# Bounds-checked expert gathers and scatter-adds that skip padding rows, with a one-time clear of the gather buffers

A Trainium2 kernel in raw Bass, reviewed for correctness before it was run.

## The reference

~~~python
import math
import jax, jax.numpy as jnp
from jax import lax
import numpy as np
D_MODEL = 1024
BATCH = 1
SEQ = 1024
DEPTH = 1
PLE_DIM = 256
BRANCH_WIDTH = D_MODEL // 2
HEAD_DIM = 128
RET_HEADS = BRANCH_WIDTH // HEAD_DIM
GDN_HEADS = BRANCH_WIDTH // HEAD_DIM
LRU_WIDTH = BRANCH_WIDTH
LRU_BLOCKS = 8
LRU_C = 8.0
CONV_WIDTH = 4
CHUNK = 64
N_BRANCHES = 3
ROPE_BASE = 10000.0
N_EXPERTS = 64
TOP_K = 8
N_GROUPS = 8
TOPK_GROUPS = 4
EXPERT_FF = 256
SHARED_FF = 256
ROUTED_SCALE = 2.5
MOE_BLOCK = 256
LN_EPS = 1e-5
DN_ALPHA = (2 * DEPTH) ** 0.25
DN_BETA = (8 * DEPTH) ** -0.25
IN_SPLITS = (BRANCH_WIDTH, BRANCH_WIDTH, BRANCH_WIDTH, BRANCH_WIDTH,
             3 * BRANCH_WIDTH, BRANCH_WIDTH, GDN_HEADS, GDN_HEADS,
             LRU_WIDTH, LRU_WIDTH,
             N_BRANCHES * D_MODEL)
D_IN = sum(IN_SPLITS)
kernel_name = 'hybrid_ret_gdn_rglru_moe_deepnorm'
def layer_norm(x, g, b):
    xf = x.astype(jnp.float32)
    mu = xf.mean(-1, keepdims=True)
    var = jnp.square(xf - mu).mean(-1, keepdims=True)
    return ((xf - mu) * lax.rsqrt(var + LN_EPS) * g + b).astype(x.dtype)
def causal_dwconv(x, w):
    c = x.shape[-1]
    return lax.conv_general_dilated(x, w[:, None, :].astype(x.dtype), window_strides=(1,),
                                    padding=[(w.shape[0] - 1, 0)],
                                    dimension_numbers=('NWC', 'WIO', 'NWC'), feature_group_count=c)
def to_chunks(t):
    b, s, h, d = t.shape
    return t.reshape(b, s // CHUNK, CHUNK, h, d).transpose(0, 3, 1, 2, 4)
def from_chunks(t):
    b, h, n, c, d = t.shape
    return t.transpose(0, 2, 3, 1, 4).reshape(b, n * c, h, d)
def rotary(x):
    s, d = x.shape[1], x.shape[-1]
    inv_freq = ROPE_BASE ** (-jnp.linspace(0.0, 1.0, d // 2, dtype=jnp.float32))
    ang = jnp.arange(s, dtype=jnp.float32)[:, None] * inv_freq[None, :]
    cos = jnp.cos(ang)[None, :, None, :]
    sin = jnp.sin(ang)[None, :, None, :]
    x1, x2 = x[..., : d // 2], x[..., d // 2:]
    return jnp.concatenate([x1 * cos - x2 * sin, x2 * cos + x1 * sin], axis=-1)
def l2norm(x):
    return x * lax.rsqrt(jnp.sum(x * x, axis=-1, keepdims=True) + 1e-6)
def retention(q, k, v):
    b, s, h, dk = q.shape
    log_gamma = jnp.log1p(-jnp.exp2(-5.0 - jnp.arange(h, dtype=jnp.float32)))
    q = rotary(q)
    k = rotary(k) * (dk ** -0.5)
    qc, kc, vc = to_chunks(q), to_chunks(k), to_chunks(v)
    pos = jnp.arange(CHUNK, dtype=jnp.float32)
    diff = pos[:, None] - pos[None, :]
    causal = diff >= 0
    intra_decay = jnp.where(causal, jnp.exp(log_gamma[:, None, None] * jnp.where(causal, diff, 0.0)), 0.0)
    scores = jnp.einsum('bhncd,bhnmd->bhncm', qc, kc) * intra_decay[None, :, None]
    o_intra = jnp.einsum('bhncm,bhnmv->bhncv', scores, vc)
    q_decay = jnp.exp(log_gamma[:, None] * (pos + 1.0))[None, :, :, None]
    k_decay = jnp.exp(log_gamma[:, None] * (CHUNK - 1.0 - pos))[None, :, :, None]
    chunk_decay = jnp.exp(log_gamma * CHUNK)[None, :, None, None]
    def step(state, xs):
        q_n, k_n, v_n = xs
        o_n = jnp.einsum('bhcd,bhdv->bhcv', q_n * q_decay, state)
        state = state * chunk_decay + jnp.einsum('bhcd,bhcv->bhdv', k_n * k_decay, v_n)
        return state, o_n
    state0 = jnp.zeros((b, h, dk, v.shape[-1]), jnp.float32)
    _, o_inter = lax.scan(step, state0, (jnp.moveaxis(qc, 2, 0), jnp.moveaxis(kc, 2, 0), jnp.moveaxis(vc, 2, 0)))
    return from_chunks(o_intra + jnp.moveaxis(o_inter, 0, 2))
def gated_delta_rule(q, k, v, beta, log_alpha):
    b, s, h, dk = q.shape
    q = q * (dk ** -0.5)
    qc, kc, vc = to_chunks(q), to_chunks(k), to_chunks(v)
    bc = to_chunks(beta[..., None])[..., 0]
    gc = jnp.cumsum(to_chunks(log_alpha[..., None])[..., 0], axis=-1)
    lower = jnp.tril(jnp.ones((CHUNK, CHUNK), bool))
    strict = jnp.tril(jnp.ones((CHUNK, CHUNK), bool), -1)
    gdiff = gc[..., :, None] - gc[..., None, :]
    decay = jnp.where(lower, jnp.exp(jnp.where(lower, gdiff, 0.0)), 0.0)
    kb = kc * bc[..., None]
    a_strict = jnp.where(strict, jnp.einsum('bhncd,bhnmd->bhncm', kb, kc) * decay, 0.0)
    t_mat = a_strict + jnp.eye(CHUNK, dtype=jnp.float32)
    u = lax.linalg.triangular_solve(t_mat, vc * bc[..., None], left_side=True, lower=True, unit_diagonal=True)
    w = lax.linalg.triangular_solve(t_mat, kb * jnp.exp(gc)[..., None], left_side=True, lower=True, unit_diagonal=True)
    qk = jnp.einsum('bhncd,bhnmd->bhncm', qc, kc) * decay
    q_dec = qc * jnp.exp(gc)[..., None]
    k_dec = kc * jnp.exp(gc[..., -1:] - gc)[..., None]
    g_last = jnp.exp(gc[..., -1])[..., None, None]
    def step(state, xs):
        u_n, w_n, qk_n, qd_n, kd_n, gl_n = xs
        v_new = u_n - jnp.einsum('bhcd,bhdv->bhcv', w_n, state)
        o_n = jnp.einsum('bhcd,bhdv->bhcv', qd_n, state) + jnp.einsum('bhcm,bhmv->bhcv', qk_n, v_new)
        state = state * gl_n + jnp.einsum('bhcd,bhcv->bhdv', kd_n, v_new)
        return state, o_n
    xs = (jnp.moveaxis(u, 2, 0), jnp.moveaxis(w, 2, 0), jnp.moveaxis(qk, 2, 0),
          jnp.moveaxis(q_dec, 2, 0), jnp.moveaxis(k_dec, 2, 0), jnp.moveaxis(g_last, 2, 0))
    state0 = jnp.zeros((b, h, dk, v.shape[-1]), jnp.float32)
    _, o = lax.scan(step, state0, xs)
    return from_chunks(jnp.moveaxis(o, 0, 2))
def rg_lru(x, w_r, b_r, w_i, b_i, lam):
    b, s, wdt = x.shape
    xb = x.reshape(b, s, LRU_BLOCKS, wdt // LRU_BLOCKS)
    r = jax.nn.sigmoid(jnp.einsum('bsgi,gij->bsgj', xb, w_r.astype(jnp.float32)).reshape(b, s, wdt) + b_r)
    i = jax.nn.sigmoid(jnp.einsum('bsgi,gij->bsgj', xb, w_i.astype(jnp.float32)).reshape(b, s, wdt) + b_i)
    log_a = -LRU_C * r * jax.nn.softplus(-lam.astype(jnp.float32))
    a = jnp.exp(log_a)
    gated_in = jnp.sqrt(-jnp.expm1(2.0 * log_a)) * (i * x)
    def combine(left, right):
        a1, h1 = left
        a2, h2 = right
        return a1 * a2, a2 * h1 + h2
    _, h = lax.associative_scan(combine, (a, gated_in), axis=1)
    return h
def hybrid_mixer(h, w_in, b_in, ret_norm_g, ret_norm_b, gdn_conv_w, gdn_a_log, gdn_dt_bias, gdn_norm_g,
                 lru_conv_w, lru_conv_b, lru_w_r, lru_b_r, lru_w_i, lru_b_i, lru_lambda, w_branch, w_out):
    b, s, d = h.shape
    f32 = jnp.float32
    split_at = [int(c) for c in np.cumsum(IN_SPLITS)[:-1]]
    (rq, rk, rv, rg, gqkv, gg, gb, ga, lx, lg, mg) = jnp.split(h @ w_in + b_in, split_at, axis=-1)
    o_ret = retention(rq.astype(f32).reshape(b, s, RET_HEADS, HEAD_DIM),
                      rk.astype(f32).reshape(b, s, RET_HEADS, HEAD_DIM),
                      rv.astype(f32).reshape(b, s, RET_HEADS, HEAD_DIM))
    mu = o_ret.mean(-1, keepdims=True)
    var = jnp.square(o_ret - mu).mean(-1, keepdims=True)
    o_ret = ((o_ret - mu) * lax.rsqrt(var + LN_EPS)).reshape(b, s, BRANCH_WIDTH) * ret_norm_g + ret_norm_b
    y_ret = jax.nn.silu(rg.astype(f32)) * o_ret
    qkv = jax.nn.silu(causal_dwconv(gqkv, gdn_conv_w)).astype(f32)
    gq, gk, gv = jnp.split(qkv, 3, axis=-1)
    q = l2norm(gq.reshape(b, s, GDN_HEADS, HEAD_DIM))
    k = l2norm(gk.reshape(b, s, GDN_HEADS, HEAD_DIM))
    v = gv.reshape(b, s, GDN_HEADS, HEAD_DIM)
    beta = jax.nn.sigmoid(gb.astype(f32))
    log_alpha = -jnp.exp(gdn_a_log.astype(f32)) * jax.nn.softplus(ga.astype(f32) + gdn_dt_bias)
    o_gdn = gated_delta_rule(q, k, v, beta, log_alpha)
    o_gdn = o_gdn * lax.rsqrt(jnp.mean(o_gdn * o_gdn, axis=-1, keepdims=True) + 1e-6) * gdn_norm_g
    y_gdn = (o_gdn * jax.nn.silu(gg.astype(f32).reshape(b, s, GDN_HEADS, HEAD_DIM))).reshape(b, s, BRANCH_WIDTH)
    xc = (causal_dwconv(lx, lru_conv_w) + lru_conv_b).astype(f32)
    y_lru = jax.nn.gelu(lg.astype(f32)) * rg_lru(xc, lru_w_r, lru_b_r, lru_w_i, lru_b_i, lru_lambda)
    branches = jnp.stack([y_ret, y_gdn, y_lru], axis=2).astype(h.dtype)
    branches = jnp.einsum('bsnw,nwd->bsnd', branches, w_branch)
    gates = jax.nn.sigmoid(mg.reshape(b, s, N_BRANCHES, d))
    return jnp.sum(gates * branches, axis=2) @ w_out
def swiglu(x, w_gu, w_down):
    gate, up = jnp.split(x @ w_gu, 2, axis=-1)
    return (jax.nn.silu(gate) * up) @ w_down
def routed_experts(xt, eidx, gw, w_gu, w_down):
    n, d = xt.shape
    e = w_gu.shape[0]
    k = eidx.shape[1]
    a = n * k
    flat_e = eidx.reshape(-1)
    flat_t = jnp.repeat(jnp.arange(n, dtype=jnp.int32), k)
    flat_w = gw.reshape(-1).astype(xt.dtype)
    order = jnp.argsort(flat_e)
    se = flat_e[order]
    counts = jnp.zeros((e,), jnp.int32).at[flat_e].add(1)
    starts = jnp.cumsum(counts) - counts
    padded = (counts + MOE_BLOCK - 1) // MOE_BLOCK * MOE_BLOCK
    pends = jnp.cumsum(padded)
    pstarts = pends - padded
    dest = pstarts[se] + jnp.arange(a, dtype=jnp.int32) - starts[se]
    n_blocks = -(-a // MOE_BLOCK) + e
    rows = n_blocks * MOE_BLOCK
    row_tok = jnp.full((rows,), n, jnp.int32).at[dest].set(flat_t[order])
    row_w = jnp.zeros((rows,), xt.dtype).at[dest].set(flat_w[order])
    blk_start = jnp.arange(n_blocks, dtype=jnp.int32) * MOE_BLOCK
    blk_e = jnp.minimum(jnp.searchsorted(pends, blk_start, side='right'), e - 1).astype(jnp.int32)
    x_pad = jnp.concatenate([xt, jnp.zeros((1, d), xt.dtype)], axis=0)
    def block(acc, inp):
        tok, wt, ex = inp
        y = swiglu(x_pad[tok], w_gu[ex], w_down[ex])
        return acc.at[tok].add((y * wt[:, None]).astype(acc.dtype)), None
    out, _ = lax.scan(block, jnp.zeros((n + 1, d), xt.dtype),
                      (row_tok.reshape(n_blocks, MOE_BLOCK), row_w.reshape(n_blocks, MOE_BLOCK), blk_e))
    return out[:n]
def moe(x, router_w, router_b, exp_w_gu, exp_w_down, sh_w_gu, sh_w_down):
    b, s, d = x.shape
    xt = x.reshape(b * s, d)
    n = xt.shape[0]
    scores = jax.nn.sigmoid((xt @ router_w).astype(jnp.float32))
    sel = scores + router_b.astype(jnp.float32)
    grp_score = lax.top_k(sel.reshape(n, N_GROUPS, N_EXPERTS // N_GROUPS), 2)[0].sum(-1)
    _, gidx = lax.top_k(grp_score, TOPK_GROUPS)
    gmask = jax.nn.one_hot(gidx, N_GROUPS, dtype=jnp.float32).sum(1) > 0
    emask = jnp.repeat(gmask, N_EXPERTS // N_GROUPS, axis=1)
    _, eidx = lax.top_k(jnp.where(emask, sel, -jnp.inf), TOP_K)
    gw = jnp.take_along_axis(scores, eidx, axis=1)
    gw = gw / jnp.sum(gw, axis=-1, keepdims=True) * ROUTED_SCALE
    routed = routed_experts(xt, eidx, gw, exp_w_gu, exp_w_down)
    shared = swiglu(xt, sh_w_gu, sh_w_down)
    return (routed + shared).reshape(b, s, d)
def setup_inputs(seed: int = 0) -> dict:
    key = jax.random.key(seed)
    ks = iter(jax.random.split(key, 40))
    L, D, W, H = DEPTH, D_MODEL, BRANCH_WIDTH, GDN_HEADS
    nrm = lambda shape, scale: jax.random.normal(next(ks), shape, jnp.float32) * scale
    gain = lambda shape: 1.0 + nrm(shape, 0.02)
    dt = jnp.exp(jax.random.uniform(next(ks), (L, H), jnp.float32, math.log(0.001), math.log(0.1)))
    a0 = jax.random.uniform(next(ks), (L, LRU_WIDTH), jnp.float32, 0.9, 0.999)
    a_base = a0 ** (1.0 / LRU_C)
    return {
        'x': nrm((BATCH, SEQ, D), 1.0),
        'p': nrm((DEPTH, BATCH, SEQ, PLE_DIM), 1.0),
        'ln_in_g': gain((D,)),
        'ln_in_b': nrm((D,), 0.02),
        'w_in': nrm((L, D, D_IN), D ** -0.5),
        'b_in': nrm((L, D_IN), 0.02),
        'ret_norm_g': gain((L, W)),
        'ret_norm_b': nrm((L, W), 0.02),
        'gdn_conv_w': nrm((L, CONV_WIDTH, 3 * W), CONV_WIDTH ** -0.5),
        'gdn_a_log': jnp.log(jax.random.uniform(next(ks), (L, H), jnp.float32, 1.0, 16.0)),
        'gdn_dt_bias': dt + jnp.log(-jnp.expm1(-dt)),
        'gdn_norm_g': gain((L, HEAD_DIM)),
        'lru_conv_w': nrm((L, CONV_WIDTH, LRU_WIDTH), CONV_WIDTH ** -0.5),
        'lru_conv_b': nrm((L, LRU_WIDTH), 0.02),
        'lru_w_r': nrm((L, LRU_BLOCKS, LRU_WIDTH // LRU_BLOCKS, LRU_WIDTH // LRU_BLOCKS), (LRU_WIDTH // LRU_BLOCKS) ** -0.5),
        'lru_b_r': nrm((L, LRU_WIDTH), 0.02),
        'lru_w_i': nrm((L, LRU_BLOCKS, LRU_WIDTH // LRU_BLOCKS, LRU_WIDTH // LRU_BLOCKS), (LRU_WIDTH // LRU_BLOCKS) ** -0.5),
        'lru_b_i': nrm((L, LRU_WIDTH), 0.02),
        'lru_lambda': jnp.log(a_base) - jnp.log1p(-a_base),
        'w_branch': nrm((L, N_BRANCHES, W, D), W ** -0.5),
        'w_out': nrm((L, D, D), D ** -0.5 * DN_BETA),
        'ln1_g': gain((L, D)),
        'ln1_b': nrm((L, D), 0.02),
        'router_w': nrm((L, D, N_EXPERTS), D ** -0.5),
        'router_b': nrm((L, N_EXPERTS), 0.01),
        'exp_w_gu': nrm((L, N_EXPERTS, D, 2 * EXPERT_FF), D ** -0.5),
        'exp_w_down': nrm((L, N_EXPERTS, EXPERT_FF, D), EXPERT_FF ** -0.5 * DN_BETA),
        'sh_w_gu': nrm((L, D, 2 * SHARED_FF), D ** -0.5),
        'sh_w_down': nrm((L, SHARED_FF, D), SHARED_FF ** -0.5 * DN_BETA),
        'ple_w_e': nrm((L, PLE_DIM, D), PLE_DIM ** -0.5 * DN_BETA),
        'ple_w_g': nrm((L, D, D), D ** -0.5),
        'ple_b_g': nrm((L, D), 0.02),
        'ln2_g': gain((L, D)),
        'ln2_b': nrm((L, D), 0.02),
    }
def reference(x, p, ln_in_g, ln_in_b, w_in, b_in, ret_norm_g, ret_norm_b, gdn_conv_w, gdn_a_log, gdn_dt_bias,
              gdn_norm_g, lru_conv_w, lru_conv_b, lru_w_r, lru_b_r, lru_w_i, lru_b_i, lru_lambda, w_branch, w_out,
              ln1_g, ln1_b, router_w, router_b, exp_w_gu, exp_w_down, sh_w_gu, sh_w_down, ple_w_e, ple_w_g,
              ple_b_g, ln2_g, ln2_b):
    h = layer_norm(x, ln_in_g, ln_in_b)
    for l in range(DEPTH):
        mix = hybrid_mixer(h, w_in[l], b_in[l], ret_norm_g[l], ret_norm_b[l], gdn_conv_w[l], gdn_a_log[l],
                           gdn_dt_bias[l], gdn_norm_g[l], lru_conv_w[l], lru_conv_b[l], lru_w_r[l], lru_b_r[l],
                           lru_w_i[l], lru_b_i[l], lru_lambda[l], w_branch[l], w_out[l])
        h = layer_norm(DN_ALPHA * h + mix, ln1_g[l], ln1_b[l])
        ffn = moe(h, router_w[l], router_b[l], exp_w_gu[l], exp_w_down[l], sh_w_gu[l], sh_w_down[l])
        ple = jax.nn.sigmoid(h @ ple_w_g[l] + ple_b_g[l]) * (p[l].astype(h.dtype) @ ple_w_e[l])
        h = layer_norm(DN_ALPHA * h + ffn + ple, ln2_g[l], ln2_b[l])
    return h
_drawn_inputs = setup_inputs
def setup_inputs(seed=0):
    import zlib
    import numpy as np
    out = dict(_drawn_inputs(seed))
    spreads = {}
    factors = {'ret_norm_g': 3.495,
     'ret_norm_b': 3.008,
     'gdn_norm_g': 3.996,
     'lru_b_r': 28.074,
     'lru_b_i': 27.242,
     'ple_b_g': 30.666,
     'ln2_g': 7.539,
     'ln2_b': 7.802}
    for name, (base, spread) in spreads.items():
        noise = np.random.default_rng([zlib.crc32(name.encode()), seed]).standard_normal(out[name].shape)
        drawn = base * np.exp(spread * noise) if base else spread * noise
        out[name] = __import__('jax').numpy.asarray(drawn.astype(out[name].dtype))
    for name, factor in factors.items():
        out[name] = (out[name] * factor).astype(out[name].dtype)
    return out
~~~

## The kernel before

This version passed the check below.

Parts that the change does not touch are left out, as marked.

~~~python
import math
from contextlib import ExitStack
import numpy as np
import concourse.bass as bass
from concourse import mybir
F32 = mybir.dt.float32
I32 = mybir.dt.int32
ALU = mybir.AluOpType
ACT = mybir.ActivationFunctionType
AX = mybir.AxisListType
P = 128
SEQ = 1024
D = 1024
NT = SEQ // P
KD = D // P
W = 512
H = 4
CH = W // P
HALF = 512
HP = P // 2
NE = 64
FF = 256
OVB = NE
NBLK = 2 * NE + OVB
RING = 5
PADR = 2 * P
QD = D // 4
QC = QD // 32
SLOTS_AT = 9
TOPK = 8
NG = 8
GS = NE // NG
PLE = 256
LEVELS = 7
LN_EPS = 1e-5
ALPHA = 2.0 ** 0.25
LRU_C = 8.0
ROUTED_SCALE = 2.5
C_RQ, C_RK, C_RV, C_RG = 0, W, 2 * W, 3 * W
C_QKV = 4 * W
C_GG = C_QKV + 3 * W
C_BA = C_GG + W
C_LX = C_BA + 2 * H
C_LG = C_LX + W
C_MG = C_LG + W
COLS = {}
# ... lines 47 to 54 left out
N_COLS = _col_plan()
CONSTS = {}
def rank_rows(r):
    for last, rows in ((2, 216), (4, 192), (8, 176), (16, 168), (24, 152), (32, 144), (36, 136)):
        if r < last:
            return rows
    return P
def place_order():
# ... lines 63 to 68 left out
PLACES = place_order()
# ... lines 70 to 79 left out
N_CONSTS = _const_plan()
GAMMA = [1.0 - 2.0 ** (-5 - h) for h in range(H)]
# ... lines 82 to 121 left out
ARENA = 53000
def build(nc, a, out):
    ctx = ExitStack()
    with ctx:
        stage_sems = []
        def sem(name):
            stage_sems.append(nc.alloc_semaphore(name=name))
# ... lines 129 to 134 left out
        A = ctx.enter_context(nc.sbuf_tensor("arena", [P, ARENA], F32))
        PS = ctx.enter_context(nc.psum_tensor("banks", [P, 8, 512], F32))
        h_d = nc.dram_tensor("h_scratch", (P, NT, D), F32).ap()
        hx_d = nc.dram_tensor("hx_scratch", (SEQ + PADR, D), F32).ap()
        hp_d = nc.dram_tensor("hp_scratch", (SEQ + PADR, D), F32).ap()
        gt_d = nc.dram_tensor("gt_scratch", (SEQ + PADR, NE), F32).ap()
        acc_d = nc.dram_tensor("acc_scratch", (SEQ + PADR, D), F32).ap()
        slot_d = nc.dram_tensor("slot_scratch", (NBLK * P, 1), F32).ap()
        y_d = {n: nc.dram_tensor(f"y_{n}_scratch", (P, CH, SEQ), F32).ap() for n in ("ret", "lru")}
# ... lines 144 to 166 left out
        r_w = [nc.alloc_semaphore(name=f"r_w{i}") for i in range(2)]
        r_par = nc.alloc_semaphore(name="r_par")
        g_w = [nc.alloc_semaphore(name=f"g_w{i}") for i in range(3)]
        o_w = [nc.alloc_semaphore(name=f"o_w{i}") for i in range(2)]
        h_saved = nc.alloc_semaphore(name="h_saved")
        ret_saved = nc.alloc_semaphore(name="ret_saved")
        pads_in = nc.alloc_semaphore(name="pads_in")
        R_RING = base + 3 * NT * W + CH * SEQ
        PADS = SEQ + 4
        G_RING = base + 3 * CH * PADS + 2 * NT * W
        G_Y = G_RING + 2 * KD * W
        L_RAW = ARENA - CH * PADS - CH * SEQ
        L_YL = ARENA - CH * SEQ
        O_W = ARENA - KD * D
# ... lines 181 to 186 left out
        R_GROUPS = (C_RQ, C_RK, C_RV, C_RG, C_LX, C_LG)
        G_GROUPS = (C_QKV, C_QKV + W, C_QKV + 2 * W, C_GG)
# ... lines 189 to 206 left out
        def ln_apply(link, dst, t, mv, rstd, g_row, b_row):
            link(nc.vector.scalar_tensor_tensor(dst[:, t, :], dst[:, t, :], mv[:, t, 0:1], g_row, ALU.subtract, ALU.mult))
            return nc.vector.scalar_tensor_tensor(dst[:, t, :], dst[:, t, :], rstd[:, t:t + 1], b_row, ALU.mult, ALU.add)
        def rstd_tile(pool, rstd, mv, t, stat, done, done0):
            pool.wait_ge(stat, t + 1)
            nc.gpsimd.tensor_scalar(rstd[:, t:t + 1], mv[:, t, 1:2], LN_EPS, None, ALU.add).then_inc(done, 1)
            pool.wait_ge(done, done0 + 2 * t + 1)
            nc.gpsimd.tensor_tensor(rstd[:, t:t + 1], rstd[:, t:t + 1], nhalf[:, 0:1], ALU.pow).then_inc(done, 1)
        region()
        q3, k3, v3 = (tok3(carve(NT * W)) for _ in range(3))
# ... lines 217 to 230 left out
        S = [carve(W) for _ in range(2)]
# ... lines 232 to 255 left out
        with nc.Block() as block:
# ... lines 257 to 287 left out
            def _(pe):
# ... lines 289 to 354 left out
                for t in range(NT):
# ... lines 356 to 370 left out
                    for hh in range(H):
                        hs = slice(hh * P, (hh + 1) * P)
                        last = nc.tensor.matmul(PS[:, 5, hs], sT[:, hs], v3[:, t, hs], start=True, stop=(t == 0))
                        if t:
                            last = nc.tensor.matmul(PS[:, 5, hs], qTd[:, hs], S[t % 2][:, hs], start=False, stop=True)
                    last.then_inc(r_o, 1)
                    lru_quarter(t, 2)
# ... lines 378 to 556 left out
        QT = 3 * CH
# ... lines 558 to 581 left out
        S = [X[:, i, :] for i in range(2)]
        M_W0 = G_RING + 2 * W
        M_SLOT = (KD + CH) * 2 * P
# ... lines 585 to 588 left out
        ORDER = (1, 0, 2)
        UNITS = KD // 2 * 3
# ... lines 591 to 608 left out
        (g_par, g_grp, g_job, g_ev, g_chain, g_cv, g_si, g_sqr, g_rows, g_rowsb, g_small, g_nea, g_bae, g_act, g_ssn, g_rn, g_sm, g_cum,
         g_cume, g_exp, g_fac, g_one) = (sem("g_" + n) for n in (
             "par", "grp", "job", "ev", "chain", "cv", "si", "sqr", "rows", "rows_sb", "small", "nea", "bae", "act", "ssn", "rn", "sm",
             "cum", "cume", "exp", "fac", "one"))
        (p_tk, p_tv, p_gb, p_rb, p_kq, p_kk, p_kbT, p_em, p_eg, p_Ee, p_k, p_v, p_B, p_at, p_qd, p_X0) = (sem("p_" + n) for n in (
# ... lines 614 to 617 left out
        LEAD = 3
# ... lines 619 to 626 left out
        with nc.Block() as block:
# ... lines 628 to 651 left out
            def _(pe):
# ... lines 653 to 827 left out
                for t in range(NT):
# ... lines 829 to 833 left out
                    for hh in range(H):
                        last = nc.tensor.matmul(hd(PS[:, 3, :], hh), hd(Xt[:, t, :], hh), hd(vb[:, t, :], hh), start=True, stop=(t == 0))
                        if t:
                            last = nc.tensor.matmul(hd(PS[:, 3, :], hh), hd(nwT[t % 2], hh), hd(S[t % 2], hh), start=False, stop=True)
                    last.then_inc(c_vn, 1)
                    if t + 1 < NT:
# ... lines 840 to 849 left out
                    for hh in range(H):
                        last = nc.tensor.matmul(hd(PS[:, bank, :], hh), raw[:, 8 + hh, ts], hd(vnew[t % 2], hh), start=True, stop=(t == 0))
                        if t:
                            last = nc.tensor.matmul(hd(PS[:, bank, :], hh), raw[:, hh, ts], hd(S[t % 2], hh), start=False, stop=True)
                    last.then_inc(c_o, 1)
                out_rows(NT - 2)
# ... lines 856 to 1194 left out
        WS = [take(4 * P).rearrange("p (k c) -> p k c", k=4) for _ in range(4)]
        sg = {(c, half): take(HALF) for c in range(2) for half in range(2)}
        assert G_Y + CH * SEQ <= O_W
        TS = [carve(4 * HALF, O_W + i * 4 * HALF).rearrange("p (k s) -> p k s", k=4) for i in (2, 0, 1, 3)]
# ... lines 1199 to 1202 left out
        BLOCKS = ((0, 0), (1, 1), (1, 0), (0, 1))
# ... lines 1204 to 1347 left out
        E_GU = R2 + 3264
        assert E_GU == R2 + 2 * D + NT * 15 + KD * NE + NE + NT * NG * NG + NT
        sh_gu = take(KD * 2 * FF).rearrange("p (k n) -> p k n", k=KD)
        sh_dn = take(2 * D).rearrange("p (f n) -> p f n", f=2)
        E_ROWS = E_GU + KD * 2 * FF + 2 * D
        G = take(NT * NE)
        sc, sel, rep = (take(NT * NE) for _ in range(3))
        m8 = take(NT * NG * 8)
        gsc, rank, gmask = (take(NT * NG) for _ in range(3))
        cmp_, eqv = (take(NT * NG * NG) for _ in range(2))
        t8 = take(NT * 8)
        den = take(NT)
        strict, ones = take(P), take(P)
        tot, off = (take(NT * NE) for _ in range(2))
        cnt, nblk, spill, one_e, cap_e, base_e = (take(NE) for _ in range(6))
        upto, eq_e, place = take(NE), take(NE), take(NE)
        over = take(NT * NE)
        e_col = take(6)
        slot_f, spill_f = take(P), take(P)
        slot_q = carve(4 * P, R2 + 2 * D + NT * 15)
        we = carve(2 * D, R2).rearrange("p (f n) -> p f n", f=2)
        up = [carve(HALF, R2 + i * HALF) for i in range(2)]
        hp = [carve(D, CONSTS["level"][0] + i * D) for i in range(2)]
        assert CONSTS["level"][0] + 2 * D <= CONSTS["ranks"][0]
        wg = carve(KD * D, base).rearrange("p (j k n) -> p j k n", j=2, k=KD)
        take = lay(R3, R3_END)
        hid = take(2 * SEQ).rearrange("p (f s) -> p f s", f=2)
        pt = take(NT * PLE).rearrange("p (t n) -> p t n", t=NT)
        pT = take(2 * SEQ).rearrange("p (f s) -> p f s", f=2)
        bg_row = take(D)
        pg = [carve(HALF, R3 + i * HALF) for i in range(2)]
        GU, DN = KD * 2 * FF, 2 * D
        NS = NE - 1
        gu = [carve(GU, at).rearrange("p (k n) -> p k n", k=KD) for at in (E_GU, base, base + GU, hT_at, hT_at + GU)]
        dn = [carve(DN, at).rearrange("p (f n) -> p f n", f=2) for at in [E_GU + GU] + [AC + i * DN for i in range(RING - 1)]]
        sl, hidT = ([carve(2 * rank_rows(0), R2 + (2 * n + i) * 2 * rank_rows(0)) for i in range(2)] for n in range(2))
        rows_at = lay(E_ROWS, R3)
        xgA = [rows_at(4 * QD) for _ in range(2)]
        xgB = [rows_at(3 * QD) for _ in range(2)]
        gtA, gtB = ([rows_at(NE) for _ in range(2)] for _ in range(2))
        xg_spill, gt_spill, yo_spill = rows_at(D), rows_at(NE), rows_at(D)
        quad_i = rows_at(4 * P).bitcast(I32)
        X_SIZE = KD * 224
        assert 8 * rank_rows(0) <= 2 * D and rank_rows(0) <= 224
        xT = [carve(X_SIZE, R3 + 2048 + i * X_SIZE) for i in range(2)]
        yoA = [carve(D, at) for at in (R3, R2 + 2 * D)]
        yoB = [carve(D, at) for at in (R3 + D, R3 + 2048 + 2 * X_SIZE)]
        assert 2048 + 2 * X_SIZE + D <= 2 * SEQ + NT * PLE + 2 * SEQ + D
        take = lay(R3 + 2 * SEQ + NT * PLE + 2 * SEQ + D, R3_END)
        gateA, gateB = ([take(2)[:, 0:1] for _ in range(2)] for _ in range(2))
        gate_spill = take(2)[:, 0:1]
        i_row, o_row = (take(2).bitcast(I32)[:, 0:1] for _ in range(2))
        acc = h
        n_g, n_b = carve(D, hT_at), carve(D, hT_at + D)
        n_stats = carve(NT * 12, R2 + 2 * D).rearrange("p (t j s) -> p t j s", t=NT, j=2)
        n_mv = carve(NT * 2, R2 + 2 * D + NT * 12).rearrange("p (t s) -> p t s", t=NT)
        n_rs = carve(NT, R2 + 2 * D + NT * 14)
        end_stage()
        o_par, o_h = sem("o_params"), sem("o_h")
        o_job, o_res, o_chain, o_stat, o_rstd, o_n, o_tp, o_hT, o_st = (sem("o_" + n) for n in (
            "job", "res", "chain", "stat", "rstd", "norm", "tp", "hT", "st"))
        e_par, e_lg, e_sc, e_chain, e_g, e_st, e_msk, e_tot, e_cnt, e_rank, e_cap, e_cols, e_rows, e_tab, e_pos = (
            sem("e_" + n) for n in ("par", "logits", "scores", "chain", "gates", "store", "mask", "totals", "count", "rank",
                                    "capacity", "cols", "rows", "tables", "pos"))
        o_perm, o_sp = sem("o_perm"), [sem(f"o_store_perm{i}") for i in range(2)]
        e_slots = [sem(f"e_slots{i}") for i in range(2)]
        f_w, f_p, f_bg, f_wg, f_we = (sem("f_" + n) for n in ("w", "p", "bg", "wg", "we"))
        f_gu, f_sl, f_up, f_hid, f_dn, f_acc, f_tp, f_pT, f_pl, f_lg, f_sg, f_pr, f_chain, f_sl2, f_slq, f_stp, f_int = (
            sem("f_" + n) for n in ("gu", "sl", "up", "hid", "dn", "acc", "tp", "pT", "pl", "lg", "sg", "pr", "chain",
                                    "slots_in", "slots_quad", "slots_t", "slots_int"))
        f_st = [sem(f"f_st{i}") for i in range(NT // 2)]
        x_wg, x_wd = ([sem(f"x_w{n}{i}") for i in range(RING)] for n in "gd")
        x_inA, x_inB = ([sem(f"x_in{n}{i}") for i in range(2)] for n in "AB")
        (x_gate, x_xt, x_xa, x_xv, x_g, x_u, x_sl, x_hid, x_dn, x_ya, x_yv, x_out) = (sem("x_" + n) for n in (
            "gate", "xt", "xa", "xv", "g", "u", "sl", "hid", "dn", "ya", "yv", "out"))
        (s_w, s_idx, s_in, s_gate, s_xt, s_xe, s_gu, s_sl, s_hid, s_dn, s_y, s_out) = (sem("s_" + n) for n in (
            "w", "idx", "in", "gate", "xt", "xe", "gu", "sl", "hid", "dn", "y", "out"))
        n_go, n_par, n_in = sem("n_go"), sem("n_par"), [sem(f"n_in{i}") for i in range(NT)]
        n_chain, n_stat, n_rstd, n_out, n_st, n_mean, n_sq = (sem("n_" + n) for n in (
            "chain", "stat", "rstd", "out", "st", "mean", "square"))
        n_neg, n_sum = (carve(NT, R2 + 2 * D + NT * 15 + i * NT) for i in range(2))
        ON_DVE = 2
        n_junk = [carve(D, hT_at + (2 + i) * D) for i in range(2)]
        gu_v = a["exp_w_gu"].rearrange("e (k p) n -> e p k n", p=P)
        hq_d = hp_d.rearrange("s (q c) -> (s q) c", q=4)
        dn_v = a["exp_w_down"].rearrange("e (f p) n -> e p f n", p=P)
        def v4(ap):
            return ap.rearrange("p (t g e) -> p t g e", t=NT, g=NG)
        def more(r):
            return place_rows(r) - P
        def groups(r):
            return -(-more(r) // 32)
        def width(r):
            return P + 32 * groups(r)
        def landed(r, second):
            return sum(16 * ((groups(q) if second else 4) + 1) for q in range(r % 2, r + 1, 2) if more(q) or not second)
        def chunks(r):
            return sum(2 if more(q) else 1 for q in range(r))
        def pair(r):
            return 2 * (r % 3)
        def table(eng, ap, i, most):
            return eng.value_load(ap[0:1, bass.ds(i, 1)], min_val=0, max_val=most)
        def n_spills(eng):
            return eng.value_load(spills[0:1, 0:1], min_val=1, max_val=OVB)
        def by_k(ap, n):
            return ap[:, 0:KD * n].rearrange("p (k n) -> p k n", k=KD)
        def by_f(ap, n):
            return ap[:, 0:2 * n].rearrange("p (f n) -> p f n", f=2)
        def bank4(b, n):
            return PS[:, b, 0:4 * n].rearrange("p (k n) -> p k n", k=4)
        def bank2(b, n):
            return PS[:, b, 0:2 * n].rearrange("p (f n) -> p f n", f=2)
        with nc.Block() as block:
            @block.sync
            def _(sp):
                sp.dma_start(h, h_d).then_inc(o_h, 16)
                sp.dma_start(g_row, row("ln1_g", 0, D)).then_inc(o_par, 16)
                sp.dma_start(b_row, row("ln1_b", 0, D)).then_inc(o_par, 16)
                sp.dma_start(wr, a["router_w"].rearrange("(k p) e -> p k e", p=P)).then_inc(e_par, 16)
                sp.dma_start(rb, row("router_b", 0, NE)).then_inc(e_par, 16)
                sp.dma_start(ltg, a["before"].rearrange("(a n) -> a n", a=1).broadcast_to([P, NT * NG * NG])).then_inc(e_par, 16)
                sp.dma_start(tok_id, a["token_id"]).then_inc(e_par, 16)
                sp.dma_start(sh_gu, a["sh_w_gu"].rearrange("(k p) n -> p k n", p=P)).then_inc(f_w, 16)
                sp.dma_start(sh_dn, a["sh_w_down"].rearrange("(f p) n -> p f n", p=P)).then_inc(f_w, 16)
                def permuted_out(t):
                    sp.wait_ge(o_perm, t + 1)
                    sp.dma_start(hp_d[t * P:(t + 1) * P, :], hp[t % 2]).then_inc(o_sp[t % 2], 16)
                for t in range(NT - 2):
                    permuted_out(t)
                sp.wait_ge(o_job, 2 * NT)
                sp.dma_start(pt, a["p"].rearrange("(t p) n -> p t n", p=P)).then_inc(f_p, 16)
                sp.dma_start(bg_row, row("ple_b_g", 0, D)).then_inc(f_bg, 16)
                wg_v = a["ple_w_g"].rearrange("(k p) n -> p k n", p=P)
                for j in range(2):
                    sp.dma_start(wg[:, j, :, :], wg_v[:, :, j * HALF:(j + 1) * HALF]).then_inc(f_wg, 16)
                permuted_out(NT - 2)
                permuted_out(NT - 1)
                sp.wait_ge(o_n, NT)
                sp.dma_start(hx_d[0:SEQ, :].rearrange("(t p) d -> p t d", p=P), h).then_inc(o_st, 16)
                sp.wait_ge(e_g, 1)
                sp.dma_start(gt_d[0:SEQ, :].rearrange("(t p) e -> p t e", p=P),
                             G.rearrange("p (t e) -> p t e", t=NT)).then_inc(e_st, 16)
                sp.wait_ge(f_hid, 4)
                sp.dma_start(we, a["ple_w_e"].rearrange("(f p) n -> p f n", p=P)).then_inc(f_we, 16)
                def gate_up_in(r):
                    e = table(sp, rank_e, r, NE - 1)
                    if r == 0:
                        sp.wait_ge(f_dn, 2 * NT)
                    elif r == 1:
                        sp.wait_ge(f_pl, 2 * NT)
                    elif r < RING:
                        sp.wait_ge(f_pl, 4 * NT)
                    else:
                        sp.wait_ge(x_u, r - RING + 1)
                    sp.dma_start(gu[r % RING], gu_v[bass.ds(e, 1)].rearrange("a p k n -> p (a k) n")).then_inc(x_wg[r % RING], 16)
                def down_in(r):
                    e = table(sp, rank_e, r, NE - 1)
                    if 0 < r < RING:
                        sp.wait_ge(f_st[r - 1], 32)
                    elif r:
                        sp.wait_ge(x_dn, chunks(r - RING + 1))
                    sp.dma_start(dn[r % RING], dn_v[bass.ds(e, 1)].rearrange("a p f n -> p (a f) n")).then_inc(x_wd[r % RING], 16)
                def sums_out(t):
                    sp.wait_ge(f_pr, NT + t + 1)
# ... lines 1512 to 1537 left out
                with sp.Fori(0, n) as j:
                    e = table(sp, spill_e, j, NE - 1)
                    sp.wait_ge(s_dn, j + 1)
                    sp.dma_start(gu[RING - 1], gu_v[bass.ds(e, 1)].rearrange("a p k n -> p (a k) n")).then_inc(s_w, 16)
                    sp.dma_start(dn[RING - 1], dn_v[bass.ds(e, 1)].rearrange("a p f n -> p (a f) n")).then_inc(s_w, 16)
                sp.wait_ge(n_go, 1)
                av = acc_d[0:SEQ, :].rearrange("(t p) d -> p t d", p=P)
# ... lines 1545 to 1757 left out
            def _(act):
# ... lines 1759 to 1787 left out
                def y_half(r, out, gate, n, c, bank):
                    act.wait_ge(x_gate, c + 1)
                    if r >= 2:
                        act.wait_ge(x_out, 16 * chunks(r - 1))
                    act.wait_ge(x_dn, c + 1)
                    last = nc.scalar.activation(out[r % 2][0:n, 0:HALF], PS[0:n, bank, :], ACT.Copy, scale=gate[r % 2][0:n, :])
# ... lines 1794 to 1829 left out
            def _(v):
# ... lines 1831 to 1946 left out
                def ple_logits(q):
# ... lines 1948 to 1951 left out
                    nc.vector.tensor_tensor(pg[q % 2], PS[:, 6 + q % 2, :], bg_row[:, j * HALF:(j + 1) * HALF],
                                            ALU.add).then_inc(f_lg, 1)
                def turn(rows, r, lo, n):
                    x = by_k(xT[r % 2], width(r))[:, :, lo:lo + 32 * n].rearrange("p c (g i) -> p g c i", i=32)
                    src = rows[r % 2][:, 0:n * QD].rearrange("p (g c j) -> p g c j", g=n, j=32)
                    nc.vector.transpose(x, src).then_inc(x_xt, 1)
                def rows_in(r):
                    if r >= 2:
                        v.wait_ge(x_u, r - 1)
                    v.wait_ge(x_inA[r % 2], landed(r, False))
                    turn(xgA, r, 0, 4)
                    if more(r):
                        v.wait_ge(x_inB[r % 2], landed(r, True))
                        turn(xgB, r, P, groups(r))
                ple_logits(0)
                for q in range(2 * NT):
# ... lines 1968 to 1975 left out
                    if q == SLOTS_AT:
                        v.wait_ge(f_stp, 1)
                        nc.vector.tensor_scalar(quad_i, PS[:, 1, :], 4.0, const("quad"), ALU.mult, ALU.add)
                        nc.vector.tensor_copy(slot_i, PS[:, 0, 0:NBLK]).then_inc(f_int, 1)
                    if q == 2 * NT - 2:
                        rows_in(0)
                v.sem_inc(s_y, 2)
                def y_half(r, out, gate, n, c, bank):
                    g = gate[r % 2][0:n, :]
                    if r >= 2:
                        v.wait_ge(x_out, 16 * chunks(r - 1))
                    v.wait_ge(x_gate, c + 1)
                    if n <= 32:
# ... lines 1989 to 1998 left out
                def gates_in(r):
                    e = table(v, rank_e, r, NE - 1)
                    if r >= 2:
                        v.wait_ge(x_ya, chunks(r - 1))
                        v.wait_ge(x_yv, chunks(r - 1))
                    v.wait_ge(x_inA[r % 2], landed(r, False))
                    nc.vector.tensor_scalar(gateA[r % 2], gtA[r % 2][:, bass.ds(e, 1)], 1.0, None, ALU.mult).then_inc(x_gate, 1)
                    if more(r):
                        v.wait_ge(x_inB[r % 2], landed(r, True))
                        nc.vector.tensor_scalar(gateB[r % 2][0:more(r), :], gtB[r % 2][0:more(r), bass.ds(e, 1)], 1.0, None,
                                                ALU.mult).then_inc(x_gate, 1)
                def outputs(r):
                    y_half(r, yoA, gateA, P, chunks(r), 6)
                    if more(r):
                        y_half(r, yoB, gateB, more(r), chunks(r) + 1, pair(r))
                v.wait_ge(e_tab, 2)
                gates_in(0)
                v.wait_ge(f_pl, 4 * NT)
                for r in range(NS):
                    n = place_rows(r)
                    if r + 1 < NS:
                        rows_in(r + 1)
                    v.wait_ge(x_sl, r + 1)
                    v.wait_ge(x_u, r + 1)
                    if r >= 2:
                        v.wait_ge(x_dn, chunks(r - 1))
                    nc.vector.tensor_tensor(by_f(hidT[r % 2], n), by_f(sl[r % 2], n), bank2(pair(r) + 1, n),
                                            ALU.mult).then_inc(x_hid, 1)
                    if r:
                        outputs(r - 1)
                    if r + 1 < NS:
                        gates_in(r + 1)
                outputs(NS - 1)
                n = n_spills(v)
                with v.Fori(0, n) as j:
                    e = table(v, spill_e, j, NE - 1)
                    v.wait_ge(s_in, 32 * j + 32)
                    v.wait_ge(s_y, 2 * j + 2)
                    nc.vector.tensor_scalar(gate_spill, gt_spill[:, bass.ds(e, 1)], 1.0, None, ALU.mult).then_inc(s_gate, 1)
                    v.wait_ge(s_xt, j + 1)
                    nc.vector.tensor_copy(by_k(xT[1], P)[:, 4:8, :], bank4(1, P)).then_inc(s_xe, 1)
                    v.wait_ge(s_sl, j + 1)
                    v.wait_ge(s_gu, j + 1)
                    nc.vector.tensor_tensor(by_f(hidT[1], P), by_f(sl[1], P), bank2(3, P), ALU.mult).then_inc(s_hid, 1)
                    v.wait_ge(s_gate, j + 1)
                    v.wait_ge(s_dn, j + 2)
                    nc.vector.tensor_scalar(yo_spill[:, HALF:2 * HALF], PS[:, 7, :], gate_spill, None, ALU.mult).then_inc(s_y, 1)
                link = chained(v, n_chain)
                for t in range(ON_DVE):
                    v.wait_ge(n_in[t], 16)
                    ln_stats(v, link, acc, n_stats, n_mv, t).then_inc(n_stat, 1)
                v.wait_ge(n_par, 32)
                for t in range(NT):
                    v.wait_ge(n_rstd, 2 * (t + 1))
                    if t < ON_DVE:
                        link(nc.vector.scalar_tensor_tensor(acc[:, t, :], acc[:, t, :], n_mv[:, t, 0:1], n_g, ALU.subtract, ALU.mult))
                    else:
                        v.wait_ge(n_sq, t - ON_DVE + 1)
                        link(nc.vector.scalar_tensor_tensor(acc[:, t, :], acc[:, t, :], n_neg[:, t:t + 1], n_g, ALU.add, ALU.mult))
                    nc.vector.scalar_tensor_tensor(acc[:, t, :], acc[:, t, :], n_rs[:, t:t + 1], n_b, ALU.mult, ALU.add).then_inc(n_out, 1)
            @block.gpsimd
            def _(pool):
                for t in range(NT):
                    rstd_tile(pool, rstd, mv, t, o_stat, o_rstd, 0)
                for q in range(4):
                    half, f = q // 2, q % 2
                    hs = hid[:, f, half * HALF:(half + 1) * HALF]
                    pool.wait_ge(f_sl, q + 1)
                    pool.wait_ge(f_up, q + 1)
                    nc.gpsimd.tensor_tensor(hs, hs, up[q % 2], ALU.mult).then_inc(f_hid, 1)
                pool.wait_ge(pads_in, 144)
                pool.wait_ge(e_pos, 1)
                for t in range(NT):
                    for k in range(TOPK):
                        i = t * TOPK + k
                        if i >= 2:
                            pool.wait_ge(e_slots[i % 2], 16 * (i // 2))
                        nc.gpsimd.indirect_dma_start(
                            out=slot_d, out_offset=bass.IndirectOffsetOnAxis(ap=pos_i[:, i:i + 1], axis=0),
                            in_=tok_id[:, t:t + 1], in_offset=None).then_inc(e_slots[i % 2], 16)
                def gather(rows, table, at, n, done):
                    nc.gpsimd.indirect_dma_start(
                        out=rows[0:n, :], out_offset=None, in_=table,
                        in_offset=bass.IndirectOffsetOnAxis(ap=at, axis=0)).then_inc(done, 16)
                def gather_place(r):
                    block, i = 2 * PLACES[r], r % 2
                    for g in range(4):
                        gather(xgA[i][:, g * QD:(g + 1) * QD], hq_d, quad_i[:, g * P + block:g * P + block + 1], P, x_inA[i])
                    gather(gtA[i], gt_d, slot_i[:, block:block + 1], P, x_inA[i])
                    if more(r):
                        for g in range(groups(r)):
                            gather(xgB[i][:, g * QD:(g + 1) * QD], hq_d, quad_i[:, g * P + block + 1:g * P + block + 2], P, x_inB[i])
                        gather(gtB[i], gt_d, slot_i[0:more(r), block + 1:block + 2], more(r), x_inB[i])
                def add_rows(rows, block, n):
                    nc.gpsimd.indirect_dma_start(
                        out=acc_d, out_offset=bass.IndirectOffsetOnAxis(ap=slot_i[0:n, block:block + 1], axis=0),
                        in_=rows[0:n, :], in_offset=None, compute_op=ALU.add).then_inc(x_out, 16)
                def add_place(r):
                    c, block = chunks(r), 2 * PLACES[r]
                    if c:
                        pool.wait_ge(x_out, 16 * c)
                    else:
                        for done in f_st:
                            pool.wait_ge(done, 32)
                    pool.wait_ge(x_ya, c + 1)
                    pool.wait_ge(x_yv, c + 1)
                    add_rows(yoA[r % 2], block, P)
                    if more(r):
                        pool.wait_ge(x_ya, c + 2)
                        pool.wait_ge(x_yv, c + 2)
                        add_rows(yoB[r % 2], block + 1, more(r))
                pool.wait_ge(f_sl2, 32)
                nc.gpsimd.tensor_copy(slot_q.rearrange("p (g q i) -> p g q i", g=4, q=4),
                                      slot_f.rearrange("p (g i) -> p g i", g=4).unsqueeze(2).broadcast_to([P, 4, 4, 32])).then_inc(f_slq, 1)
                for i in range(2):
                    pool.wait_ge(o_sp[i], 8 * NT)
                pool.wait_ge(o_st, 16)
                pool.wait_ge(e_st, 16)
                pool.wait_ge(f_int, 1)
                gather_place(0)
                gather_place(1)
                for r in range(2, NS + 3):
                    if r < NS:
                        pool.wait_ge(x_xt, chunks(r - 1))
                        pool.wait_ge(x_gate, chunks(r - 1))
                        gather_place(r)
                    elif r == NS:
                        gather(xg_spill, hx_d, slot_i[:, 2 * NS:2 * NS + 1], P, s_in)
                        gather(gt_spill, gt_d, slot_i[:, 2 * NS:2 * NS + 1], P, s_in)
                    if 0 <= r - 4 < NS:
                        add_place(r - 4)
                add_place(NS - 1)
                pool.wait_ge(x_out, 16 * chunks(NS))
                n = n_spills(pool)
                with pool.Fori(0, n) as j:
                    pool.wait_ge(s_in, 32 * j + 32)
                    pool.nop(nofuse=True)
                    nc.gpsimd.tensor_copy(o_row, slot_i[:, bass.ds(j + 2 * NS, 1)]).then_inc(s_idx, 1)
                    nc.gpsimd.tensor_copy(i_row, slot_i[:, bass.ds(j + 2 * NS + 1, 1)]).then_inc(s_idx, 1)
                    pool.wait_ge(s_idx, 2 * j + 2)
                    pool.wait_ge(s_xt, j + 1)
                    pool.wait_ge(s_gate, j + 1)
                    pool.nop(nofuse=True)
                    nc.gpsimd.indirect_dma_start(out=xg_spill, out_offset=None, in_=hx_d,
                                                 in_offset=bass.IndirectOffsetOnAxis(ap=i_row, axis=0)).then_inc(s_in, 16)
                    nc.gpsimd.indirect_dma_start(out=gt_spill, out_offset=None, in_=gt_d,
                                                 in_offset=bass.IndirectOffsetOnAxis(ap=i_row, axis=0)).then_inc(s_in, 16)
                    pool.wait_ge(s_y, 2 * j + 4)
                    pool.nop(nofuse=True)
                    nc.gpsimd.indirect_dma_start(out=acc_d, out_offset=bass.IndirectOffsetOnAxis(ap=o_row, axis=0),
                                                 in_=yo_spill, in_offset=None, compute_op=ALU.add).then_inc(s_out, 16)
                    pool.wait_ge(s_out, 16 * j + 16)
                    pool.nop(nofuse=True)
                pool.wait_ge(s_in, 32 * n + 32)
                pool.nop(nofuse=True)
                pool.sem_inc(n_go, 1)
                for t in range(NT):
                    if t < ON_DVE:
                        pool.wait_ge(n_stat, t + 1)
                        nc.gpsimd.tensor_scalar(n_rs[:, t:t + 1], n_mv[:, t, 1:2], LN_EPS, None, ALU.add).then_inc(n_rstd, 1)
                    else:
                        pool.wait_ge(n_sq, t - ON_DVE + 1)
                        nc.gpsimd.tensor_scalar(n_rs[:, t:t + 1], n_sum[:, t:t + 1], 1.0 / D, LN_EPS, ALU.mult, ALU.add).then_inc(n_rstd, 1)
                    pool.wait_ge(n_rstd, 2 * t + 1)
                    nc.gpsimd.tensor_tensor(n_rs[:, t:t + 1], n_rs[:, t:t + 1], nhalf[:, 0:1], ALU.pow).then_inc(n_rstd, 1)
def lay_out(inputs):
    f = {n: np.ascontiguousarray(np.asarray(x)) for n, x in inputs.items()}
    one = {n: (x if n in ("x", "p", "ln_in_g", "ln_in_b") else x[0]) for n, x in f.items()}
    one["p"] = f["p"][0, 0]
    cols = np.zeros((P, N_COLS), np.float32)
    def put(name, v):
        at, n = COLS[name]
        cols[:, at:at + n] = np.reshape(v, (n, P)).T
    b = one["b_in"]
    put("b_rg", b[C_RG:C_RG + W])
    put("b_qkv", b[C_QKV:C_QKV + 3 * W])
    put("b_gg", b[C_GG:C_GG + W])
    put("b_lx", b[C_LX:C_LX + W])
    put("b_lg", b[C_LG:C_LG + W])
    put("b_mg", b[C_MG:C_MG + 3 * D])
    put("ret_g", one["ret_norm_g"])
    put("ret_b", one["ret_norm_b"])
    put("gdn_w", one["gdn_conv_w"])
    put("gdn_g", one["gdn_norm_g"])
    put("lru_w", one["lru_conv_w"])
    put("lru_cb", one["lru_conv_b"])
    put("lru_br", one["lru_b_r"])
    put("lru_bi", one["lru_b_i"])
    put("lru_lam", one["lru_lambda"])
    one["cols"] = cols
    one["consts"] = constant_table()
    before = np.broadcast_to(np.arange(NG)[None, :] < np.arange(NG)[:, None], (NT, NG, NG))
    one["before"] = before.reshape(-1).astype(np.float32)
    one["token_id"] = np.arange(SEQ, dtype=np.float32).reshape(NT, P).T
    one["pad_id"] = np.arange(SEQ, SEQ + P, dtype=np.float32)
    for n in ("ret_norm_g", "ret_norm_b", "gdn_conv_w", "gdn_norm_g", "lru_conv_w", "lru_conv_b", "lru_b_r",
              "lru_b_i", "lru_lambda"):
        del one[n]
    return {n: np.ascontiguousarray(x) for n, x in one.items()}
def kernel(**inputs):
    import concourse.bacc as _bacc
    from concourse.bass_utils import run_bass_kernel_spmd as _run
    nc = _bacc.Bacc("TRN2", target_bir_lowering=False, num_devices=1)
    arrays = lay_out(inputs)
    a = {n: nc.dram_tensor(f"in_{n}", x.shape, F32, kind="ExternalInput").ap() for n, x in arrays.items()}
    out = nc.dram_tensor("out", (1, SEQ, D), F32, kind="ExternalOutput").ap()
# ... lines 2205 to 2208 left out
~~~

## The change

Unused slots in the expert blocks hold pad ids of SEQ and above, and the kernel used to fetch zero rows for them and add zero results to pad rows of the accumulator. The change gives the gathers issued through the `gather` helper and the per-place scatter-adds a bounds check with `oob_is_err=False`, so pad slots move no data there. Since a skipped row leaves its destination untouched, the four gather buffers `xgA` and `xgB` are zeroed once on GpSimd before the first gather. A new semaphore, `x_clean`, orders that clear ahead of the gathers.

~~~diff
--- before.py
+++ after.py
@@ -1421,8 +1421,9 @@
         (x_gate, x_xt, x_xa, x_xv, x_g, x_u, x_sl, x_hid, x_dn, x_ya, x_yv, x_out) = (sem("x_" + n) for n in (
             "gate", "xt", "xa", "xv", "g", "u", "sl", "hid", "dn", "ya", "yv", "out"))
         (s_w, s_idx, s_in, s_gate, s_xt, s_xe, s_gu, s_sl, s_hid, s_dn, s_y, s_out) = (sem("s_" + n) for n in (
             "w", "idx", "in", "gate", "xt", "xe", "gu", "sl", "hid", "dn", "y", "out"))
+        x_clean = sem("x_clean")
         n_go, n_par, n_in = sem("n_go"), sem("n_par"), [sem(f"n_in{i}") for i in range(NT)]
         n_chain, n_stat, n_rstd, n_out, n_st, n_mean, n_sq = (sem("n_" + n) for n in (
             "chain", "stat", "rstd", "out", "st", "mean", "square"))
         n_neg, n_sum = (carve(NT, R2 + 2 * D + NT * 15 + i * NT) for i in range(2))
@@ -2075,25 +2076,27 @@
                             pool.wait_ge(e_slots[i % 2], 16 * (i // 2))
                         nc.gpsimd.indirect_dma_start(
                             out=slot_d, out_offset=bass.IndirectOffsetOnAxis(ap=pos_i[:, i:i + 1], axis=0),
                             in_=tok_id[:, t:t + 1], in_offset=None).then_inc(e_slots[i % 2], 16)
-                def gather(rows, table, at, n, done):
+                def gather(rows, table, at, n, done, last=SEQ - 1):
                     nc.gpsimd.indirect_dma_start(
                         out=rows[0:n, :], out_offset=None, in_=table,
-                        in_offset=bass.IndirectOffsetOnAxis(ap=at, axis=0)).then_inc(done, 16)
+                        in_offset=bass.IndirectOffsetOnAxis(ap=at, axis=0),
+                        bounds_check=last, oob_is_err=False).then_inc(done, 16)
                 def gather_place(r):
                     block, i = 2 * PLACES[r], r % 2
                     for g in range(4):
-                        gather(xgA[i][:, g * QD:(g + 1) * QD], hq_d, quad_i[:, g * P + block:g * P + block + 1], P, x_inA[i])
+                        gather(xgA[i][:, g * QD:(g + 1) * QD], hq_d, quad_i[:, g * P + block:g * P + block + 1], P, x_inA[i], 4 * SEQ - 1)
                     gather(gtA[i], gt_d, slot_i[:, block:block + 1], P, x_inA[i])
                     if more(r):
                         for g in range(groups(r)):
-                            gather(xgB[i][:, g * QD:(g + 1) * QD], hq_d, quad_i[:, g * P + block + 1:g * P + block + 2], P, x_inB[i])
+                            gather(xgB[i][:, g * QD:(g + 1) * QD], hq_d, quad_i[:, g * P + block + 1:g * P + block + 2], P, x_inB[i], 4 * SEQ - 1)
                         gather(gtB[i], gt_d, slot_i[0:more(r), block + 1:block + 2], more(r), x_inB[i])
                 def add_rows(rows, block, n):
                     nc.gpsimd.indirect_dma_start(
                         out=acc_d, out_offset=bass.IndirectOffsetOnAxis(ap=slot_i[0:n, block:block + 1], axis=0),
-                        in_=rows[0:n, :], in_offset=None, compute_op=ALU.add).then_inc(x_out, 16)
+                        in_=rows[0:n, :], in_offset=None, bounds_check=SEQ - 1, oob_is_err=False,
+                        compute_op=ALU.add).then_inc(x_out, 16)
                 def add_place(r):
                     c, block = chunks(r), 2 * PLACES[r]
                     if c:
                         pool.wait_ge(x_out, 16 * c)
@@ -2109,13 +2112,16 @@
                         add_rows(yoB[r % 2], block + 1, more(r))
                 pool.wait_ge(f_sl2, 32)
                 nc.gpsimd.tensor_copy(slot_q.rearrange("p (g q i) -> p g q i", g=4, q=4),
                                       slot_f.rearrange("p (g i) -> p g i", g=4).unsqueeze(2).broadcast_to([P, 4, 4, 32])).then_inc(f_slq, 1)
+                pool.wait_ge(e_st, 16)
+                nc.gpsimd.memset(carve(8 * QD + 6 * QD, E_ROWS), 0.0).then_inc(x_clean, 1)
                 for i in range(2):
                     pool.wait_ge(o_sp[i], 8 * NT)
                 pool.wait_ge(o_st, 16)
                 pool.wait_ge(e_st, 16)
                 pool.wait_ge(f_int, 1)
+                pool.wait_ge(x_clean, 1)
                 gather_place(0)
                 gather_place(1)
                 for r in range(2, NS + 3):
                     if r < NS:
~~~

## The check

The check is the build for the chip, then a run in the instruction-level simulator with its race detector on. The run must end, and the outputs must be finite and agree with the reference within bounds. The ways it can end:

A. it passes
B. a data race: two accesses to the same memory (SBUF, PSUM or DRAM) that nothing orders, a PSUM bank conflict among them
C. a semaphore race: a wait that different increments can meet, or an increment or clear that is not ordered with a wait and can change what the wait sees
D. deadlock or hang: instructions wait on each other for ever, whether the build finds the cycle, the simulator stops, or the run times out
E. NaN or inf turns up in an output or on the way
F. wrong values: finite, but they differ from the reference by more than the check allows
G. a read of memory that was never written or still holds another tile's data, or an access out of bounds
H. the build refuses the kernel: no space, an operand or instruction that the hardware rules do not allow, or a check of the builder such as low-precision accumulation
I. the chip stops the program with an error

## The review, before the run

**Bounds.** Tokens are 0..1023 and the input `pad_id` is `np.arange(SEQ, SEQ + P)`, so pad ids start at 1024. `SEQ - 1` separates them if the limit is the largest legal index. Quarter rows use `quad_i`, which is 4·slot plus `const("quad")`, presumably 0..3. The largest token index is 4·1023+3 = 4095 = `4 * SEQ - 1`, and the smallest pad index is 4096. All `xgA` and `xgB` calls pass this limit. The `gt_d` and `hx_d` calls take the default.

**Extent of the clear.** `rows_at` starts at E_ROWS. `xgA` is 2·1024 words and `xgB` is 2·768, together 3584 = 14·QD, which is what `carve(8 * QD + 6 * QD, E_ROWS)` covers.

**Clear against earlier users (least trusted place).** The memset covers `G`, `sc`, `sel`, `rep`, `m8`, `gsc`, `rank`, `gmask`, `cmp_` and the first 320 words of `eqv`. It now runs before `f_int`, whereas the first write there used to come after it.
- The SP read of `G` is closed by the new `pool.wait_ge(e_st, 16)`.
- VectorE routing is closed by `pool.wait_ge(e_pos, 1)` earlier in the same stream, since positions depend on masks, counts and bases.
- PE reads of the masks feed the counts, so they precede `e_pos` too.
- At `SLOTS_AT` the visible VectorE code touches `quad_i` (offset 5952) and `slot_i`. `slot_f` starts at 6222. None lies below 3584.
- Part of the VectorE routing code is hidden, so a late scratch use of `rep` or `cmp_` cannot be fully excluded.

**Clear against gathers.** The memset increments `x_clean` once. Pool waits for 1 before `gather_place(0)`. `turn` follows through `x_inA` and `x_inB`.

**Uncleared gates.** `gtA` and `gtB` lie at 3584..3840, over the tail of `eqv` and all of `t8`. Those were written by routing, so they should be finite. A pad row in `gateA` or `gateB` is stale, but `x` and gate rows share a slot, so a gate row never gathered goes with a zero `x` row. Later trips leave an older token's row. These values stay in their own token column through `nc.vector.transpose`, the matmuls and the row scale. `add_rows` then skips the row by the same bound. No real token receives them.

**Spill block.** `xg_spill` (3840..4864) and `gt_spill` (4864..4928) are not cleared, and the first gather into them now skips pads. They overlay `den`, `strict`, `ones`, `tot` and `off`, which hold small finite values. A PE transpose does not mix finite rows. The in-loop scatter has no bounds check, so it adds finite junk to `acc_d` rows 1024 and up. Those rows are allocated, and the final read is `acc_d[0:SEQ, :]`. In-loop gathers still fetch zero pad rows.

**Counts.** No DMA is added or removed, so `landed`, `chunks` and `32 * j + 32` still hold, provided a DMA with skipped rows posts its full 16.

**Deadlock.** SP's gate store depends on `o_job`, `o_n`, `e_g` and the permuted stores. None of these needs Pool work after the new wait. `f_slq` is posted before it.

**Reuse in flight.** `gather_place(r)` still waits on `x_xt` and `x_gate` at `chunks(r - 1)`. The scatter-adds of a place still wait on `x_out` for those of all earlier places.

**Semaphores and build.** The last stage visibly uses about 112 semaphores, so one more is safe if earlier stages return theirs. The Trainium skill's overview gives 256 per core. The DMA page puts indirect and accumulating DMAs on GpSimd, where these are. Combining the bounds check with `compute_op` is the only new build question.

**Numerics.** Real rows receive the same data and arithmetic as before.

A 84%, B 4%, C 1%, D 1%, E 3%, F 3%, G 1%, H 2%, I 1%.

Forecast: A

## The result

The version passed the check. It also gave the right result on a Trainium2 chip.

## An earlier try

An earlier version of this change produced NaN or inf:

~~~text
NonfiniteError: arena has 983 nonfinite elements, 8.726917613636363%
~~~

From that version to this one:

~~~diff
--- before.py
+++ after.py
@@ -1416,18 +1416,19 @@
             sem("f_" + n) for n in ("gu", "sl", "up", "hid", "dn", "acc", "tp", "pT", "pl", "lg", "sg", "pr", "chain",
                                     "slots_in", "slots_quad", "slots_t", "slots_int"))
         f_st = [sem(f"f_st{i}") for i in range(NT // 2)]
         x_wg, x_wd = ([sem(f"x_w{n}{i}") for i in range(RING)] for n in "gd")
         x_inA, x_inB = ([sem(f"x_in{n}{i}") for i in range(2)] for n in "AB")
         (x_gate, x_xt, x_xa, x_xv, x_g, x_u, x_sl, x_hid, x_dn, x_ya, x_yv, x_out) = (sem("x_" + n) for n in (
             "gate", "xt", "xa", "xv", "g", "u", "sl", "hid", "dn", "ya", "yv", "out"))
         (s_w, s_idx, s_in, s_gate, s_xt, s_xe, s_gu, s_sl, s_hid, s_dn, s_y, s_out) = (sem("s_" + n) for n in (
             "w", "idx", "in", "gate", "xt", "xe", "gu", "sl", "hid", "dn", "y", "out"))
+        x_clean = sem("x_clean")
         n_go, n_par, n_in = sem("n_go"), sem("n_par"), [sem(f"n_in{i}") for i in range(NT)]
         n_chain, n_stat, n_rstd, n_out, n_st, n_mean, n_sq = (sem("n_" + n) for n in (
             "chain", "stat", "rstd", "out", "st", "mean", "square"))
         n_neg, n_sum = (carve(NT, R2 + 2 * D + NT * 15 + i * NT) for i in range(2))
         ON_DVE = 2
         n_junk = [carve(D, hT_at + (2 + i) * D) for i in range(2)]
         gu_v = a["exp_w_gu"].rearrange("e (k p) n -> e p k n", p=P)
         hq_d = hp_d.rearrange("s (q c) -> (s q) c", q=4)
         dn_v = a["exp_w_down"].rearrange("e (f p) n -> e p f n", p=P)
@@ -2106,23 +2107,26 @@
                     pool.wait_ge(x_yv, c + 1)
                     add_rows(yoA[r % 2], block, P)
                     if more(r):
                         pool.wait_ge(x_ya, c + 2)
                         pool.wait_ge(x_yv, c + 2)
                         add_rows(yoB[r % 2], block + 1, more(r))
                 pool.wait_ge(f_sl2, 32)
                 nc.gpsimd.tensor_copy(slot_q.rearrange("p (g q i) -> p g q i", g=4, q=4),
                                       slot_f.rearrange("p (g i) -> p g i", g=4).unsqueeze(2).broadcast_to([P, 4, 4, 32])).then_inc(f_slq, 1)
+                pool.wait_ge(e_st, 16)
+                nc.gpsimd.memset(carve(8 * QD + 6 * QD, E_ROWS), 0.0).then_inc(x_clean, 1)
                 for i in range(2):
                     pool.wait_ge(o_sp[i], 8 * NT)
                 pool.wait_ge(o_st, 16)
                 pool.wait_ge(e_st, 16)
                 pool.wait_ge(f_int, 1)
+                pool.wait_ge(x_clean, 1)
                 gather_place(0)
                 gather_place(1)
                 for r in range(2, NS + 3):
                     if r < NS:
                         pool.wait_ge(x_xt, chunks(r - 1))
                         pool.wait_ge(x_gate, chunks(r - 1))
                         gather_place(r)
                     elif r == NS:
                         gather(xg_spill, hx_d, slot_i[:, 2 * NS:2 * NS + 1], P, s_in)
~~~

## Which parts matter

Each of these was run through the same check:

- the change without its part at lines 2095 to 2095 (from `in_=rows[0:n, :], in_offset=None, compute_op=ALU.add).then_inc(x_out, `) of the kernel before: passed the check
- the change without its part at lines 2113 to 2118 (from `for i in range(2):`) of the kernel before: produced NaN or inf ("NonfiniteError: arena has 983 nonfinite elements, 8.726917613636363%")

## Why

**The clear is what keeps the numbers finite.** A skipped pad row leaves its destination bytes as they were. Without the clear, the first gathers would leave routing scratch in `xgA` and `xgB`, which start at `E_ROWS`, where `G`, `sc`, `sel`, `rep`, `m8` and others were carved.

Two runs decide this. The earlier try had the bounds checks but no memset, and leaving out the part at lines 2113 to 2118 removes the clear and its waits again. Both gave "arena has 983 nonfinite elements, 8.726917613636363%".

**The extent fits.** `xgA` takes 2·1024 words and `xgB` 2·768. Their sum, 3584, equals `carve(8 * QD + 6 * QD, E_ROWS)`. A clear of the `xgA` part alone would leave `xgB` with old bytes (not run).

One clear is enough, because later trips with the same `r % 2` meet only zeros or rows that an earlier gather fetched.

**Order before the clear.** SP copies `G` to `gt_d` and posts `e_st`. The new `pool.wait_ge(e_st, 16)` stands before the memset, so that read is over. The old wait comes after the memset. Routing work is held off by `pool.wait_ge(e_pos, 1)` earlier in the Pool stream. Some routing code is left out above, but the race detector was on and the run passed.

**Order after the clear.** The memset increments `x_clean` once, and `pool.wait_ge(x_clean, 1)` precedes `gather_place(0)`. Without it, the race detector would find nothing that orders the first gathers after the zeros (not run).

**Bounds.** Real tokens end at 1023 and pads start at 1024. In quarter rows, if `const("quad")` spans 0 to 3 as its use suggests, the limits are 4095 and 4096. The `hq_d` gathers pass `4 * SEQ - 1`. Had they taken the default `SEQ - 1`, quarter rows of tokens from 256 up would have been skipped and the values would be wrong (not run).

**Skipped scatter rows.** The change without the scatter's bound (line 2095) also passed, so that bound is not needed for the result. It fits the code: pad rows of `acc_d` are allocated, and the last stage reads `acc_d[0:SEQ, :]`.

**Counts.** No DMA was added or removed. The run ended, so the waits on `x_inA`, `x_inB`, `x_out` and `s_in` were met with rows skipped.

**Not settled.** The message names neither the operand nor the bytes. Its figures imply a view of 11264 elements, which is 128·88, and 88 is `rank_rows(0) - P`. A second-half operand would fit. 983 is not a multiple of 128, so whole columns were not bad throughout. Finite but huge scratch that overflowed in the expert product would fit. Scratch that was itself non-finite fits less well if the operand came out of the expert product, since one bad element of a row would be expected to spoil that row's whole column there.

`gtA`, `gtB`, `xg_spill` and `gt_spill` are not cleared. The pass shows they did no harm on these inputs, not that they never could.

## On a chip

A simulator pass leaves open whether a gather on the chip with skipped rows still posts its full semaphore count, and what stale bytes the uncleared gate and spill buffers hold there. The Trainium skill's DMA page says a DMA generated on GpSimd has all 16 engines post the increment whatever the shape, but it does not speak of rows skipped by a bounds check. The chip run shown gave the right result, which covers its own inputs; other routings have nothing shown.

## The review in hindsight

The review forecast A, and that is the result. The deciding steps were the word count of the clear (3584 on both sides), the new `e_st` wait before it and the `x_clean` wait after it; the runs without the clear show it to be necessary.

One argument was weaker than it looked: "Those were written by routing, so they should be finite", used for `gtA` and `gtB`, and likewise "which hold small finite values" for the spill buffers. The region just below was also routing scratch, and using it uncleared gave non-finite elements. Having been written is no evidence that the values are finite, or small enough to survive a product of two projections. For `gtA` and `gtB` the firmer ground was the other half: stale values stay in their own token's column and, as far as the printed code shows, do not reach a real row. For the spill buffers the review argued from finite values and from the final read of `acc_d[0:SEQ, :]`. That half protects the output, but not a check for NaN or inf on the way, so the chance for E rested on left-out code.

For the stale gate rows the review took the scatter's bound as what keeps junk out: "`add_rows` then skips the row by the same bound". The run without that bound passed too; the read of `acc_d[0:SEQ, :]` already shuts out the pad rows.

## What to carry to other kernels

When a gather starts to skip rows that it used to fetch, its destination keeps whatever the memory held before, so clear every buffer it fills or show that its old contents are harmless. Do not take "written earlier" for "safe": here reused routing scratch produced non-finite elements although pad rows never reach the final read. Order such a clear on both sides: after the last read and the last write of the old contents on every engine and DMA queue, and before the first gather by a wait on its completion.
